# A change to a kernel

A Trainium2 kernel in raw Bass. Each change is traced through the code before it is run; then its result is given, and at the end why.

## The inputs

From the reference program:

~~~python
D_MODEL = 1024
BATCH = 1
SEQ = 512
DEPTH = 1
D_MIX = D_MODEL
MLSTM_WIDTH = D_MIX // 2
N_MLSTM_HEADS = 4
HEAD_DIM = MLSTM_WIDTH // N_MLSTM_HEADS
POOL_WIDTH = D_MIX - MLSTM_WIDTH
POOL_WINDOWS = (2, 4, 8, 16)
N_POOL_GROUPS = len(POOL_WINDOWS)
POOL_GROUP_DIM = POOL_WIDTH // N_POOL_GROUPS
CONV_WIDTH = 4
CHUNK = 64
D_FF = 2816
EPS = 1e-6
OFF_QK = 0
OFF_V = 2 * MLSTM_WIDTH
OFF_O = 3 * MLSTM_WIDTH
OFF_G = 4 * MLSTM_WIDTH
OFF_P = OFF_G + 2 * N_MLSTM_HEADS
D_IN_PROJ = OFF_P + POOL_WIDTH
kernel_name = "hymba_mlstm_pool_macaron"
_drawn_inputs = setup_inputs
def setup_inputs(seed: int = 0) -> dict:
    key = jax.random.key(seed)
    ks = jax.random.split(key, 24)
    nrm = lambda k, shape, scale: jax.random.normal(k, shape, jnp.float32) * scale
    gain = lambda k, shape: 1.0 + 0.1 * jax.random.normal(k, shape, jnp.float32)
    col_scale = jnp.ones((D_IN_PROJ,), jnp.float32).at[OFF_G:OFF_P].set(0.1)
    w_in = nrm(ks[5], (DEPTH, D_MODEL, D_IN_PROJ), D_MODEL ** -0.5) * col_scale
    b_i = nrm(ks[6], (DEPTH, N_MLSTM_HEADS), 0.1)
    b_f = jnp.linspace(3.0, 6.0, N_MLSTM_HEADS, dtype=jnp.float32)[None, :] + nrm(ks[7], (DEPTH, N_MLSTM_HEADS), 0.1)
    return {
        "x": nrm(ks[0], (BATCH, SEQ, D_MODEL), 1.0),
        "ffn1_norm": gain(ks[1], (DEPTH, D_MODEL)),
        "ffn1_w_gate": nrm(ks[2], (DEPTH, D_MODEL, D_FF), D_MODEL ** -0.5),
        "ffn1_w_up": nrm(ks[3], (DEPTH, D_MODEL, D_FF), D_MODEL ** -0.5),
        "ffn1_w_down": nrm(ks[4], (DEPTH, D_FF, D_MODEL), D_FF ** -0.5),
        "mix_norm": gain(ks[8], (DEPTH, D_MODEL)),
        "w_in": w_in,
        "b_gates": jnp.concatenate([b_i, b_f], axis=-1),
        "conv_w": nrm(ks[9], (DEPTH, CONV_WIDTH, 2 * MLSTM_WIDTH), CONV_WIDTH ** -0.5),
        "conv_b": nrm(ks[10], (DEPTH, 2 * MLSTM_WIDTH), 0.01),
        "mh_norm": gain(ks[11], (DEPTH, MLSTM_WIDTH)),
        "pool_w": nrm(ks[12], (DEPTH, N_POOL_GROUPS, POOL_GROUP_DIM, POOL_GROUP_DIM), POOL_GROUP_DIM ** -0.5),
        "pool_scale": gain(ks[13], (DEPTH, POOL_WIDTH)),
        "w_out": nrm(ks[14], (DEPTH, D_MIX, D_MODEL), D_MIX ** -0.5),
        "ffn2_norm": gain(ks[15], (DEPTH, D_MODEL)),
        "ffn2_w_gate": nrm(ks[16], (DEPTH, D_MODEL, D_FF), D_MODEL ** -0.5),
        "ffn2_w_up": nrm(ks[17], (DEPTH, D_MODEL, D_FF), D_MODEL ** -0.5),
        "ffn2_w_down": nrm(ks[18], (DEPTH, D_FF, D_MODEL), D_FF ** -0.5),
        "final_norm": gain(ks[19], (D_MODEL,)),
    }
def setup_inputs(seed=0):
    import zlib
    import numpy as np
    out = dict(_drawn_inputs(seed))
    spreads = {}
    factors = {'conv_b': 24.57}
    for name, (base, spread) in spreads.items():
        noise = np.random.default_rng([zlib.crc32(name.encode()), seed]).standard_normal(out[name].shape)
        drawn = base * np.exp(spread * noise) if base else spread * noise
        out[name] = __import__('jax').numpy.asarray(drawn.astype(out[name].dtype))
    for name, factor in factors.items():
        out[name] = (out[name] * factor).astype(out[name].dtype)
    return out
~~~

## The kernel

This version passes the check below. Parts that the changes do not touch are left out, as marked.

~~~python
from contextlib import ExitStack
import numpy as np
import concourse.bass as bass
from concourse import mybir
F32 = mybir.dt.float32
F32R = mybir.dt.float32r
I32 = mybir.dt.int32
ALU = mybir.AluOpType
ACT = mybir.ActivationFunctionType
P = 128
T = 512
D = 1024
# ... lines 13 to 15 left out
HEADS = 4
TB = T // P
# ... lines 18 to 32 left out
DN1 = UPP1 + 2 * PLAIN[0]
MIX = DN1 + DN_UNITS * KD
QK_UNIT = [MIX + i for i in (1, 2, 3, 4, 6, 7, 9, 10)]
V_UNIT = [MIX + i for i in (5, 8, 11, 12)]
O_UNIT = MIX + 13
PL_UNIT = O_UNIT + HEADS
WO_UNIT = PL_UNIT + HEADS
UPP2 = WO_UNIT + KD
DN2 = UPP2 + 2 * PLAIN[1]
N_UNITS = DN2 + DN_UNITS * KD
SUP = (N_UNITS, N_UNITS + 2 * NSP[0])
AFTER = (DN1, DN2)
N_ROWS = N_UNITS + 2 * (NSP[0] + NSP[1])
PLAIN_BANKS = ((0, 1), (2, 3), (4, 5), (6, 1))
HALF = T // 2
KH = KD // 2
PLACE = {1: 0, 5: 1, 6: 2, 2: 3, 7: 4, 4: 5, 3: 7}
T_OF = {7: 0, 6: 1, 4: 2}
STORES = ((0, 2), (2, 2), (4, 2), (6, 1), (7, 1))
FIRST_SQ = 1
WARMUPS = 5
# ... lines 54 to 60 stand in the diff
V_MH = V_CONVB + KD
V_PSC = V_MH + HEADS
V_BG = V_PSC + HEADS
V_MEAN_D = V_BG + 1
V_MEAN_H = V_MEAN_D + 1
V_INV = V_MEAN_H + 1
N_VEC = V_INV + HEADS * MAXWIN
S_OFF = {0: 0, 1: 512, 3: 896, 2: 1024}
S_COLS = 1280
def build_layer(nc, weights, pool_w, x_t, vecs, consts, out):
    ctx = ExitStack()
    with ctx:
        def sb(name, shape, dt=F32):
            return ctx.enter_context(nc.sbuf_tensor(name, shape, dt))
        def sem(name):
            return ctx.enter_context(nc.semaphore(name))
        raw = sb("raw", [P, RAWS, UNIT])
        sums = sb("sums", [P, 4, T])
        w_hi = sb("w_hi", [P, SLOTS, UNIT], F32R)
        w_lo = sb("w_lo", [P, SLOTS, UNIT], F32R)
        x = sb("x", [P, KD, T])
        xg_hi = sb("xg_hi", [P, KD, T], F32R)
        xg_lo = sb("xg_lo", [P, KD, T], F32R)
        act_hi = sb("act_hi", [P, FB, T], F32R)
        act_lo = sb("act_lo", [P, FB, T], F32R)
        QK, VB, SC, PO, PW, NM, SEL = 0, 8, 12, 15, 17, 18, 19
        work = sb("work", [P, 5, T])
        rinv = sb("rinv", [P, T])
        vec = sb("vec", [P, N_VEC])
        ident = sb("ident", [P, P])
        ones = sb("ones", [P, P])
        mask = sb("mask", [P, P])
        rcol = sb("rcol", [P, TB])
        ycol = sb("ycol", [P, TB])
        tcol = sb("tcol", [P, TB])
        bcol = sb("bcol", [P, TB])
        acol = sb("acol", [P, TB])
        qcol = sb("qcol", [P, TB])
        dcol = sb("dcol", [P, TB])
        cols = sb("cols", [P, 2 * TB * HEADS])
        emcol = sb("emcol", [P, TB * HEADS])
        em2 = sb("em2", [P, TB * HEADS])
        with ExitStack() as ffn_only:
            xe_hi = ffn_only.enter_context(nc.sbuf_tensor("xe_hi", [P, 3, KH, HALF], F32R))
            xe_lo = ffn_only.enter_context(nc.sbuf_tensor("xe_lo", [P, 3, KH, HALF], F32R))
        with ExitStack() as start_only:
# ... lines 107 to 112 stand in the diff
        g_full, u_full = work[:, 0], work[:, 1]
        g_half = (work[:, 0, 0:HALF], work[:, 0, HALF:T])
        u_half = (work[:, 1, 0:HALF], work[:, 1, HALF:T])
        p1_sb = (work[:, 2, 0:HALF], work[:, 2, HALF:T])
        p5_sb = (work[:, 3, 0:HALF], work[:, 3, HALF:T])
        u2_sb = (work[:, 4, 0:HALF], work[:, 4, HALF:T])
        b1_sb = sums[:, 1]
        tt = sums[:, 2:4].rearrange("p a n -> p (a n)")
        ps_a = ps[:, 7, 0:HALF]
        ps_b = (ps[:, 4, 0:HALF], ps[:, 5, 0:HALF])
        ps_c = (ps[:, 6, 0:HALF], ps[:, 0, 0:HALF])
# ... lines 124 to 130 stand in the diff
        pool_u = (work[:, 2], work[:, 0])
        pool_sums = ((work[:, 3], work[:, 4]), (arena[:, 0], arena[:, 1]))
        neg_m = (act_hi[0:HEADS, NM], act_lo[0:HEADS, NM])
        sel = act_hi[0:HEADS, SEL]
        p_hi = act_hi[:, SC:SC + 3].rearrange("p a n -> p (a n)")[:, 0:S_COLS]
        p_lo = act_lo[:, SC:SC + 3].rearrange("p a n -> p (a n)")[:, 0:S_COLS]
        ps_sc = ps[:, 2:5].rearrange("p a n -> p (a n)")[:, 0:S_COLS]
        ps_num, ps_col, ps_rep = ps[:, 5], ps[:, 6], ps[:, 7]
        qk_bank = (1, 4, 3)
        v_bank = (0, 7, 5, 6)
        r_bank = (2, 7, 7, 7)
        def proj_bank(i):
            return (1 + i) % 2
        raw_in = [sem(f"raw_in{i}") for i in range(RAWS)]
        x_in = [sem(f"x_in{i}") for i in range(KD)]
        first_in = [sem(f"first_in{i}") for i in range(KD)]
        vec_in, const_in, pw_in, stored = sem("vec_in"), sem("const_in"), sem("pw_in"), sem("stored")
        first_hi, first_lo = sem("first_hi"), sem("first_lo")
        early_hi, early_lo, half_used = sem("early_hi"), sem("early_lo"), sem("half_used")
        hi_made, lo_made, unit_used = sem("hi_made"), sem("lo_made"), sem("unit_used")
        x_new, xhi_made, xg_made = sem("x_new"), sem("xhi_made"), sem("xg_made")
# ... lines 152 to 169 left out
        o_scaled, o_made = sem("o_scaled"), sem("o_made")
        r_rep, r_copied, r_diag_made, e_made = sem("r_rep"), sem("r_copied"), sem("r_diag_made"), sem("e_made")
        sc_made, p_made, p_hi_made, p_split = sem("sc_made"), sem("p_made"), sem("p_hi_made"), sem("p_split")
        ks_step, ks_made = sem("ks_step"), sem("ks_made")
        num_made, sqn_made, t1_made, ms_h = sem("num_made"), sem("sqn_made"), sem("t1_made"), sem("ms_h")
        hcol_step, h_rep, hm_made = sem("hcol_step"), sem("h_rep"), sem("hm_made")
# ... lines 176 to 186 left out
        def f32(ap):
            return ap.bitcast(F32)
# ... lines 189 to 268 left out
        def _(pe):
# ... lines 270 to 306 left out
            def mean_columns(stage):
                pe.wait_ge(ssq_made, KD * (stage + 1))
                for tb in range(TB):
# ... lines 310 to 312 left out
            def replicate(stage):
                pe.wait_ge(col_step, STEPS * (stage + 1))
                spread_columns(ps_rep, range(TB)).then_inc(rep_made, 1)
# ... lines 316 to 443 left out
            def mixer():
# ... lines 445 to 456 left out
                def scores(h):
# ... lines 458 to 461 left out
                    else:
                        pe.wait_ge(p_made, h)
                    pe.wait_ge(qk_made, 2 * h + 2)
                    for S in range(TB):
                        w = T - S * P
                        keys, queries = slice(S * P, (S + 1) * P), slice(S * P, T)
                        mm = three_passes(ps_sc[:, S_OFF[S]:S_OFF[S] + w],
                                          act_hi[:, QK + 4 + h, keys], act_lo[:, QK + 4 + h, keys],
                                          act_hi[:, QK + h, queries], act_lo[:, QK + h, queries],
                                          True, True)
                    mm.then_inc(sc_made, 1)
                def values(h):
                    pe.wait_ge(p_split, h + 1)
                    if h == 0:
                        pe.wait_ge(v_made, TB)
                    else:
                        pe.wait_ge(t1_made, h)
                    for S in range(TB):
                        w = T - S * P
                        v = slice(h * P, (h + 1) * P)
# ... lines 482 to 489 stand in the diff
                def head_mean(h):
                    pe.wait_ge(sqn_made, h + 1)
                    pe.wait_ge(hcol_step, HSTEPS * h + 1)
                    for tb in range(TB):
                        mm = pe.matmul(ps_col[:, SUMW * TB + tb:SUMW * TB + tb + 1], sqn[:, tb * P:(tb + 1) * P],
                                       scalar_of(V_MEAN_H), start=True, stop=True)
                    mm.then_inc(ms_h, 1)
                def head_rep(h):
                    pe.wait_ge(hcol_step, HSTEPS * (h + 1))
                    pe.wait_ge(r_copied, min(h + 3, HEADS))
                    spread_columns(ps_rep, range(TB)).then_inc(h_rep, 1)
                def proj(i, mean_of=None, rep_of=None):
                    n = O_UNIT + i
                    if i == 1:
                        pe.wait_ge(v_made, 1)
                    elif 2 <= i < HEADS + 2:
                        pe.wait_ge(o_scaled, i - 1)
                    elif i >= HEADS + 2:
                        pe.wait_ge(pu_made, i - 1 - HEADS)
                    def before(k):
# ... lines 510 to 512 left out
                        if mean_of is not None and k == MEAN_AT[i]:
# ... lines 514 to 517 left out
                def pool_mix(i):
                    g = HEADS - 1 - i
                    if i == 0:
                        pe.wait_ge(pw_made, 1)
                        pe.wait_ge(p_made, HEADS)
# ... lines 523 to 531 left out
                for n in range(MIX + 1, O_UNIT):
# ... lines 533 to 542 left out
                    for kk in range(2):
# ... lines 544 to 546 left out
                        for tb in range(TB):
# ... lines 548 to 551 left out
                    if i == 2:
                        pe.wait_ge(cm_made, 1)
                        pe.wait_ge(u_made, 6)
                        for what in range(2):
                            rows = arena[0:HEADS, 1 if what == 0 else 3]
                            for tb in range(TB):
# ... lines 558 to 618 left out
        def _(act):
            act.preload_act_table_set("silu_and_others")
            def split_hi(k, seen, loads, first=False):
# ... lines 622 to 624 left out
                act.activation(w_hi[:, k % SLOTS], raw[:, k % RAWS], ACT.Copy).then_inc(hi_made, 1)
            def prep_x(d, stage):
# ... lines 627 to 630 left out
                if stage < 3:
                    hi = xg_hi[:, d] if stage == 1 else plain_x(d, 0)
                    act.activation(hi, x[:, d], ACT.Copy, scale=scalar_of(V_GAIN + stage * KD + d)
# ... lines 634 to 639 left out
            def terms_first(p, k):
                if k > 0:
                    act.wait_ge(t_step, 4 * (p * KH + k))
                act.activation(b1_sb, x[:, k], ACT.Copy, scale=scalar_of(V_GAIN + 2 * p * KD + k)).then_inc(b1_made, 1)
            def terms_hi(p, k):
                act.wait_ge(t_step, 4 * (p * KH + k) + 1)
                act.activation(xg_hi[:, k, HALF:T], tt[:, 0:HALF], ACT.Copy).then_inc(t_hi_made, 1)
                act.wait_ge(t_step, 4 * (p * KH + k) + 4)
                act.activation(xe_hi[:, :, k], tt[:, HALF:].rearrange("p (a n) -> p a n", n=HALF), ACT.Copy
                               ).then_inc(t_hi_made, 1)
            def own_block(p):
                act.wait_ge(xg_made, KD * 2 * p + KH)
                act.activation(xg_hi[:, 0:KH, 0:HALF], f32(act_hi[:, XP:FB, 0:HALF]), ACT.Copy).then_inc(b11_made, 1)
                act.activation(xg_lo[:, 0:KH, 0:HALF], f32(act_lo[:, XP:FB, 0:HALF]), ACT.Copy).then_inc(b11_made, 1)
            def ffn_up(base, p, stage):
                q = AFTER[p]
                def hi_of(i, s, par):
# ... lines 657 to 664 left out
                    act.activation(factor(i, par, p)[0], src, ACT.Copy).then_inc(f_hi[i], 1)
# ... lines 666 to 668 left out
                def act_high(f):
                    act.wait_ge(prod_made, f + (p * FB + 1))
                    hi = act_hi[:, bass.ds(f, 1)].rearrange("p a n -> p (a n)")
                    act.activation(hi, u_full, ACT.Copy).then_inc(act_hi_made, 1)
                def split_after(j):
# ... lines 674 to 679 left out
                    act.activation(w_hi[:, n % SLOTS], raw[:, n % RAWS], ACT.Copy).then_inc(hi_made, 1)
                def iteration(s, par, head=False, tail=False):
                    act.wait_ge(p_done[1], s + (SB[p] + 1))
                    act.activation(p1_sb[par], ps_b[par], ACT.Copy).then_inc(p1_copied, 1)
# ... lines 684 to 688 left out
                    act.activation(p5_sb[par], ps_c[par], ACT.Copy).then_inc(p5_copied, 1)
# ... lines 690 to 699 left out
                    act.activation(u2_sb[par], ps_b[par], ACT.Copy).then_inc(u2_copied, 1)
# ... lines 701 to 719 left out
                if p == 0:
# ... lines 721 to 723 left out
                    act.activation(w_hi[:, 0, 0:T], raw[:, 0, 0:T], ACT.Copy).then_inc(early_hi, 1)
# ... lines 725 to 730 left out
                    act.activation(w_hi[:, 0, T:], raw[:, 0, T:], ACT.Copy).then_inc(hi_made, 1)
# ... lines 732 to 778 left out
            def out_blocks(base, per, stage):
                for d in range(KD):
# ... lines 781 to 795 left out
                    if stage == 3:
                        act.wait_ge(sq_made, KD * stage + d - FIRST_SQ + 1)
                        act.activation(x[:, d], x[:, d], ACT.Copy, scale=scalar_of(V_GAIN + 3 * KD + d)
                                       ).then_inc(gained, 1)
            def last_gains():
                for a in range(2):
                    at = slice(a * HALF, (a + 1) * HALF)
                    act.wait_ge(last_sq, a + 1)
                    act.activation(x[:, KD - 1, at], x[:, KD - 1, at], ACT.Copy,
                                   scale=scalar_of(V_GAIN + 4 * KD - 1)).then_inc(gained, 1)
            def mixer():
                nxt = [MIX + SLOTS]
                def split_next():
                    split_hi(nxt[0], nxt[0], loads_of(nxt[0]))
                    nxt[0] += 1
                split_next()
# ... lines 812 to 814 left out
                act.activation(arena[fr, 1], arena[fr, 0], ACT.Abs, bias=vec[fr, V_BG:V_BG + 1]).then_inc(g_act, 1)
                act.wait_ge(g_act, 1)
                act.activation(arena[fr, 1], arena[fr, 1], ACT.Exp, scale=-1.0).then_inc(g_act, 1)
                act.wait_ge(g_act, 2)
                act.activation(arena[fr, 1], arena[fr, 1], ACT.Ln, bias=ones[fr, 0:1]).then_inc(g_act, 1)
                def finish_qk(i):
# ... lines 821 to 824 left out
                    act.activation(act_hi[:, QK + h + HEADS * is_k], work[:, 2 + i % 2], ACT.Copy,
                                   scale=K_SCALE if is_k else 1.0).then_inc(qk_hi_made, 1)
                def copy_r(h):
                    act.wait_ge(r_rep, h + 1)
                    if h >= 2:
                        act.wait_ge(r_diag_made, h - 1)
                    act.activation(r_all[h % 2], ps[:, r_bank[h]], ACT.Copy).then_inc(r_copied, 1)
                pending = None
                for n in range(MIX + 1, V_UNIT[2]):
# ... lines 834 to 837 left out
                            act.wait_ge(qk_made, i - 1)
                        b = i // 2 + HEADS * (i % 2)
                        act.activation(work[:, 2 + i % 2], work[:, i % 2], ACT.Identity,
                                       bias=scalar_of(V_CONVB + b), scale=scalar_of(V_CONVW + 4 * b + 3)
                                       ).then_inc(conv0, 1)
                    else:
                        finish_qk(pending)
                        pending = None
                    split_next()
                    if pending is not None:
                        finish_qk(pending)
                    pending = i if n in QK_UNIT else None
                copy_r(0)
                finish_qk(pending)
                act.wait_ge(cols_made, 2)
                act.activation(emcol[:], mcol, ACT.Exp, scale=-1.0).then_inc(cols_made, 1)
                def gate(h):
                    act.wait_ge(o_scaled, h + 1)
                    act.activation(gate_of[h % 2], gate_of[h % 2], ACT.Sigmoid).then_inc(o_made, 1)
                def weights_of(h):
# ... lines 858 to 880 stand in the diff
                        act.wait_ge(ms_h, h)
                    act.activation(sqn, ps_num, ACT.Square).then_inc(sqn_made, 1)
                def mixed_hi(h):
                    act.wait_ge(hm_made, h + 1)
                    act.activation(act_hi[:, QK + h], t1, ACT.Copy).then_inc(mix_hi_made, 1)
                def pool_hi(i):
                    act.wait_ge(pool_done, i + 1)
                    if i >= 2:
                        act.wait_ge(pm_made, i - 1)
                    act.activation(act_hi[:, PO + i % 2], pool_sums[i % 2][(HEADS - i) % 2], ACT.Copy).then_inc(pool_hi_made, 1)
                def pool_mixed_hi(i):
                    g = HEADS - 1 - i
                    act.wait_ge(pm_made, i + 1)
                    act.activation(act_hi[:, QK + HEADS + g], ps[:, 2 + i % 2], ACT.Copy,
                                   scale=scalar_of(V_PSC + g)).then_inc(pmx_hi, 1)
                weights_of(0)
                for tb in range(TB):
                    act.wait_ge(unit_used, V_UNIT[3] + 1)
                    act.activation(act_hi[:, VB + tb], ps[:, v_bank[tb]], ACT.Copy, scale=rcol[:, tb:tb + 1]
                                   ).then_inc(v_hi_made, 1)
# ... lines 901 to 927 stand in the diff
                pool_hi(0)
                split_next()
                pool_hi(1)
                pool_mixed_hi(0)
                pool_hi(2)
                split_next()
                pool_mixed_hi(1)
                pool_hi(3)
                pool_mixed_hi(2)
                pool_mixed_hi(3)
                assert nxt[0] == WO_UNIT + SLOTS
            for k in range(KD):
                act.wait_ge(first_in[k], 16)
                act.activation(first_w(w_hi, k), first4[:, k].rearrange("p (a n) -> p a n", n=P), ACT.Copy
                               ).then_inc(first_hi if k < KD - SLOTS else hi_made, 1)
                if k == 0:
                    act.wait_ge(vec_in, 16)
                prep_x(k, 0)
                if k == 0:
                    act.activation(ssq, x[:, 0], ACT.Square).then_inc(ssq_made, 1)
# ... lines 948 to 956 left out
        def _(pool):
# ... lines 958 to 961 left out
            pool.dma_start(arena[:, 4], pool_w).then_inc(pw_in, 16)
            win = 0
            for i in range(HEADS):
# ... lines 965 to 967 left out
                for s in range(g + 1):
# ... lines 969 to 973 left out
                    pool.tensor_tensor(dst[:, sh:T], src[:, sh:T], src[:, 0:T - sh], ALU.add).then_inc(win_step, 1)
# ... lines 975 to 981 left out
        def _(dve):
            def split_lo(k, seen):
                dve.wait_ge(hi_made, seen + 1)
                dve.tensor_tensor(w_lo[:, k % SLOTS], raw[:, k % RAWS], f32(w_hi[:, k % SLOTS]),
                                  ALU.subtract).then_inc(lo_made, 1)
            def split_xg(d, stage):
                dve.wait_ge(xhi_made, KD * stage + d + 1)
                hi, lo = (xg_hi[:, d], xg_lo[:, d]) if stage == 1 else (plain_x(d, 0), plain_x(d, 1))
                dve.scalar_tensor_tensor(lo, x[:, d], scalar_of(V_GAIN + stage * KD + d),
                                         f32(hi), ALU.mult, ALU.subtract).then_inc(xg_made, 1)
            def add_square(d, stage):
# ... lines 993 to 998 left out
                dve.tensor_tensor(ssq, ssq, sq[n % 2], ALU.add).then_inc(ssq_made, 1)
# ... lines 1000 to 1002 left out
            def rsqrt(step, count, c=slice(0, TB)):
                def then(ins):
                    nonlocal count
                    ins.then_inc(step, 1)
                    count += 1
                    dve.wait_ge(step, count)
                then(dve.tensor_scalar(ycol[:, c].bitcast(I32), acol[:, c].bitcast(I32), -0.5, RSQRT_SEED, ALU.mult, ALU.add))
                then(dve.scalar_tensor_tensor(tcol[:, c], ycol[:, c], -RSQRT_A, acol[:, c], ALU.mult, ALU.mult))
                then(dve.tensor_tensor(tcol[:, c], tcol[:, c], ycol[:, c], ALU.mult))
                then(dve.scalar_tensor_tensor(ycol[:, c], tcol[:, c], RSQRT_A * RSQRT_B, ycol[:, c], ALU.add, ALU.mult))
                then(dve.tensor_tensor(tcol[:, c], acol[:, c], ycol[:, c], ALU.mult))
                then(dve.tensor_tensor(tcol[:, c], tcol[:, c], ycol[:, c], ALU.mult))
                then(dve.tensor_scalar(bcol[:, c], tcol[:, c], 0.375, -1.25, ALU.mult, ALU.add))
                then(dve.tensor_tensor(bcol[:, c], bcol[:, c], tcol[:, c], ALU.mult))
                then(dve.scalar_tensor_tensor(ycol[:, c], bcol[:, c], 1.875, ycol[:, c], ALU.add, ALU.mult))
                return count
            def inverse_rms(stage, c=slice(0, TB)):
                base = STEPS * stage
                dve.wait_ge(ms_made, stage + 1)
                dve.tensor_scalar(acol[:, c], ps_rep[:, c], EPS, None, ALU.add).then_inc(col_step, 1)
# ... lines 1023 to 1031 left out
            def terms(p, k):
# ... lines 1033 to 1040 left out
                dve.tensor_tensor(t1, b12, b11, ALU.subtract).then_inc(t_step, 1)
                dve.scalar_tensor_tensor(t3, x22, far, b12, ALU.mult, ALU.subtract).then_inc(t_step, 1)
                dve.wait_ge(t_step, at + 2)
                dve.tensor_tensor(t2, t3, b11, ALU.add).then_inc(t_step, 1)
                dve.wait_ge(t_step, at + 3)
                dve.scalar_tensor_tensor(t4, x21, far, t2, ALU.mult, ALU.subtract).then_inc(t_step, 1)
            def terms_lo(p, k):
                dve.wait_ge(t_hi_made, 2 * (p * KH + k) + 1)
                dve.tensor_tensor(xg_lo[:, k, HALF:T], tt[:, 0:HALF], f32(xg_hi[:, k, HALF:T]),
                                  ALU.subtract).then_inc(te_made, 1)
                dve.wait_ge(t_step, 4 * (p * KH + k) + 4)
                dve.wait_ge(t_hi_made, 2 * (p * KH + k) + 2)
                dve.tensor_tensor(xe_lo[:, :, k], tt[:, HALF:].rearrange("p (a n) -> p a n", n=HALF),
                                  f32(xe_hi[:, :, k]), ALU.subtract).then_inc(te_made, 1)
            def ffn_up(base, p, stage):
                q = AFTER[p]
                def sum_1(s):
                    dve.wait_ge(blk_in[2], s * 16 + 16 * (SB[p] + 1))
                    dve.wait_ge(blk_in[3], s * 16 + 16 * (SB[p] + 1))
                    dve.tensor_tensor(s_sum[1], block_of(p, 2), block_of(p, 3), ALU.add).then_inc(s_made[1], 1)
                def sum_3(s, first=False):
# ... lines 1062 to 1066 left out
                    dve.tensor_tensor(s_sum[3], block_of(p, 0), block_of(p, 2), ALU.subtract).then_inc(s_made[3], 1)
                def sum_2(s):
                    dve.wait_ge(s_made[1], s + (SB[p] + 1))
                    dve.tensor_tensor(s_sum[2], s_sum[1], block_of(p, 0), ALU.subtract).then_inc(s_made[2], 1)
                def sum_4(s, first=False):
# ... lines 1072 to 1075 left out
                    dve.tensor_tensor(s_sum[4], block_of(p, 1), s_sum[2], ALU.subtract).then_inc(s_made[4], 1)
                def lo_of(i, s, par):
# ... lines 1078 to 1081 left out
                    dve.tensor_tensor(lo, src, f32(hi), ALU.subtract).then_inc(f_lo[i], 1)
                def act_low(f):
# ... lines 1084 to 1086 left out
                    dve.tensor_tensor(lo, u_full, f32(hi), ALU.subtract).then_inc(act_made, 1)
# ... lines 1088 to 1098 left out
                def gate(s, par):
                    dve.wait_ge(p_done[3], s + (SB[p] + 1))
                    dve.wait_ge(u2_copied, s + (SB[p] + 1))
                    dve.tensor_tensor(g_half[1], ps_c[par], u2_sb[par], ALU.add).then_inc(c12_made, 1)
                    dve.wait_ge(c11_made, s + (SB[p] + 1))
                    dve.wait_ge(c12_made, s + (SB[p] + 1))
                    dve.tensor_tensor(g_full, g_full, rinv[:], ALU.mult).then_inc(gate_scaled, 1)
# ... lines 1106 to 1111 left out
                def corner_11(s, par):
# ... lines 1113 to 1115 left out
                    dve.tensor_tensor(g_half[0], ps_a, p1_sb[par], ALU.add).then_inc(c11_made, 1)
                def corner_22(s, par):
# ... lines 1118 to 1120 left out
                    dve.tensor_tensor(u_half[1], ps_b[par], p5_sb[par], ALU.add).then_inc(c22_made, 1)
                def iteration(s, par, head=False, tail=False):
# ... lines 1123 to 1128 left out
                    if not head:
                        gate(s - 1, 1 - par)
# ... lines 1131 to 1150 left out
                if p == 0:
                    terms(0, 0)
                    dve.wait_ge(early_hi, 1)
                    dve.tensor_tensor(w_lo[:, 0, 0:T], raw[:, 0, 0:T], f32(w_hi[:, 0, 0:T]), ALU.subtract).then_inc(early_lo, 1)
# ... lines 1155 to 1158 left out
                    dve.tensor_tensor(w_lo[:, 0, T:], raw[:, 0, T:], f32(w_hi[:, 0, T:]), ALU.subtract).then_inc(lo_made, 1)
# ... lines 1160 to 1210 left out
                gate(NSP[p] - 1, 1)
# ... lines 1212 to 1216 left out
            def out_blocks(base, per, stage, acc_of, scaled):
                for d in range(KD if stage < 3 else KD - 1):
# ... lines 1219 to 1223 left out
                    if scaled:
                        dve.tensor_tensor(work[:, d % 2], acc_of(d), rinv[:], ALU.mult).then_inc(y_scaled, 1)
                        dve.wait_ge(y_scaled, KD * (stage == 3) + d + 1)
                        dve.scalar_tensor_tensor(x[:, d], work[:, d % 2], 0.5, x[:, d],
                                                 ALU.mult, ALU.add).then_inc(x_new, 1)
                    else:
                        dve.tensor_tensor(x[:, d], acc_of(d), x[:, d], ALU.add).then_inc(x_new, 1)
# ... lines 1231 to 1240 left out
            def mixer():
                nxt = [MIX + SLOTS]
                def split_next():
                    split_lo(nxt[0], nxt[0])
                    nxt[0] += 1
# ... lines 1246 to 1249 left out
                gsc, lf = arena[:, 0], arena[:, 2]
                def gates_in():
                    dve.tensor_tensor(arena[0:36, 0], ps[0:36, 2], rinv[0:36, :], ALU.mult).then_inc(g_dve, 1)
                    dve.wait_ge(g_dve, 1)
                    dve.tensor_scalar(lf[fr], gsc[fr], vec[fr, V_BG:V_BG + 1], 0.0, ALU.add, ALU.min).then_inc(g_dve, 1)
                    dve.tensor_scalar(gsc[R], gsc[R], vec[R, V_BG:V_BG + 1], None, ALU.add).then_inc(g_dve, 1)
                B, M, m = arena[R, 1], arena[R, 5], arena[R, 3]
                def gates_then(ins, count):
                    ins.then_inc(g_dve, 1)
                    dve.wait_ge(g_dve, count)
                def gates_first():
                    dve.wait_ge(g_dve, 3)
                    dve.wait_ge(g_act, 3)
                    gates_then(dve.tensor_tensor(lf[fr], lf[fr], arena[fr, 1], ALU.subtract), 4)
                    gates_then(dve.tensor_copy(lf[R], lf[fr]), 5)
                    gates_then(dve.tensor_tensor_scan(B, lf[R], lf[R], 0.0, ALU.add, ALU.min), 6)
                    gates_then(dve.tensor_tensor(B, gsc[R], B, ALU.subtract), 7)
                def gates_second():
                    gates_then(dve.tensor_tensor_scan(M, B, B, 0.0, ALU.max, ALU.max), 8)
                    gates_then(dve.tensor_scalar(neg_m[0], M, -1.0, None, ALU.mult), 9)
                    dve.scalar_tensor_tensor(neg_m[1], M, -1.0, f32(neg_m[0]), ALU.mult, ALU.subtract)
                    for h in range(HEADS):
                        dve.tensor_scalar(sel[:, h * P:(h + 1) * P], ones[R, :], ident[R, h:h + 1], None, ALU.mult)
                    dve.tensor_tensor_scan(m, lf[R], gsc[R], 0.0, ALU.add, ALU.max).then_inc(cm_made, 1)
                def taps(i):
# ... lines 1275 to 1278 left out
                    for back in range(1, 4):
                        ins = dve.scalar_tensor_tensor(a[:, back:T], u[:, 0:T - back],
                                                       scalar_of(V_CONVW + 4 * b + 3 - back), a[:, back:T],
                                                       ALU.mult, ALU.add)
                        if back < 3:
                            ins.then_inc(conv_step, 1)
                            dve.wait_ge(conv_step, 2 * i + back)
                    ins.then_inc(conv_done, 1)
                def qk_lo(i):
                    b = i // 2 + HEADS * (i % 2)
                    dve.wait_ge(qk_hi_made, i + 1)
                    dve.scalar_tensor_tensor(act_lo[:, QK + b], work[:, 2 + i % 2], K_SCALE if i % 2 else 1.0,
                                             f32(act_hi[:, QK + b]), ALU.mult, ALU.subtract).then_inc(qk_made, 1)
                def diagonal(h):
                    dve.wait_ge(r_copied, h + 1)
                    if h >= 1:
                        dve.wait_ge(e_made, h)
                    dve.tensor_tensor(r_diag.rearrange("p (a n) -> p a n", n=P),
                                      r_all[h % 2].rearrange("p (a n) -> p a n", n=P),
                                      mask[:].unsqueeze(1).broadcast_to([P, TB, P]), ALU.add).then_inc(r_diag_made, 1)
                gates_in()
                split_next()
                pending = None
                for n in range(MIX + 1, V_UNIT[2]):
# ... lines 1303 to 1308 left out
                    if n < QK_UNIT[7]:
                        split_next()
                        if pending is not None:
                            qk_lo(pending)
                    pending = i if n in QK_UNIT else None
                    if n == V_UNIT[0]:
                        gates_first()
                    if n == V_UNIT[1]:
                        gates_second()
                dve.wait_ge(cols_made, 1)
                dve.tensor_copy(cols[:], ps[:, 3, 0:2 * TB * HEADS]).then_inc(cols_made, 1)
                taps(7)
                qk_lo(6)
                diagonal(0)
                split_next()
                qk_lo(7)
                dve.wait_ge(cols_made, 3)
                dve.scalar_tensor_tensor(em2[:], emcol[:], EPS, emcol[:], ALU.mult, ALU.mult).then_inc(cols_made, 1)
                def gate(h):
                    dve.wait_ge(unit_used, O_UNIT + h + 1)
                    dve.tensor_tensor(gate_of[h % 2], ps[:, proj_bank(h)], rinv[:], ALU.mult).then_inc(o_scaled, 1)
# ... lines 1330 to 1340 stand in the diff
                    def then(ins):
                        nonlocal count
                        ins.then_inc(hcol_step, 1)
                        count += 1
                        dve.wait_ge(hcol_step, count)
                    then(dve.tensor_copy(qcol[:], ps_col[:, 0:SUMW * TB:SUMW]))
                    then(dve.scalar_tensor_tensor(dcol[:], qcol[:], EPS, qcol[:], ALU.mult, ALU.mult))
                    if h == 0:
                        dve.wait_ge(cols_made, 4)
                    then(dve.tensor_tensor(dcol[:], dcol[:], em2[:, h:16:4], ALU.max))
                def head_product(h):
                    dve.wait_ge(sqn_made, h + 1)
                    dve.wait_ge(o_made, h + 1)
                    if h >= 1:
                        dve.wait_ge(mix_made, h)
                    dve.scalar_tensor_tensor(t1, ps_num, scalar_of(V_MH + h), gate_of[h % 2],
                                             ALU.mult, ALU.mult).then_inc(t1_made, 1)
                def head_rsqrt(h):
                    count = HSTEPS * h + 3
                    dve.wait_ge(ms_h, h + 1)
                    dve.scalar_tensor_tensor(acol[:], ps_col[:, SUMW * TB:SUMW * TB + TB], TINY, dcol[:],
                                             ALU.add, ALU.add).then_inc(hcol_step, 1)
                    dve.wait_ge(hcol_step, count + 1)
# ... lines 1364 to 1369 stand in the diff
                    dve.wait_ge(mix_hi_made, h + 1)
                    dve.tensor_tensor(act_lo[:, QK + h], t1, f32(act_hi[:, QK + h]),
                                      ALU.subtract).then_inc(mix_made, 1)
                def pool_in(i):
                    dve.wait_ge(unit_used, PL_UNIT + i + 1)
                    dve.tensor_tensor(pool_u[i % 2], ps[:, proj_bank(HEADS + i)], rinv[:], ALU.mult).then_inc(pu_made, 1)
                def pool_mean(i):
                    g = HEADS - 1 - i
                    u, s, dst = pool_u[i % 2], pool_sums[i % 2][g % 2], pool_sums[i % 2][(g + 1) % 2]
                    dve.wait_ge(win_step, sum(HEADS - k for k in range(i + 1)))
                    dve.wait_ge(pu_made, i + 1)
                    inv = vec[:, V_INV + MAXWIN * g:V_INV + MAXWIN * (g + 1)]
                    dve.tensor_tensor(dst[:, 0:MAXWIN], s[:, 0:MAXWIN], inv, ALU.mult).then_inc(pool_step, 1)
                    dve.scalar_tensor_tensor(dst[:, MAXWIN:T], s[:, MAXWIN:T], 1.0 / WINDOWS[g], u[:, MAXWIN:T],
                                             ALU.mult, ALU.subtract)
                    dve.wait_ge(pool_step, i + 1)
                    dve.tensor_tensor(dst[:, 0:MAXWIN], dst[:, 0:MAXWIN], u[:, 0:MAXWIN],
                                      ALU.subtract).then_inc(pool_done, 1)
                def pool_lo(i):
                    dve.wait_ge(pool_done, i + 1)
                    dve.wait_ge(pool_hi_made, i + 1)
                    dve.tensor_tensor(act_lo[:, PO + i % 2], pool_sums[i % 2][(HEADS - i) % 2],
                                      f32(act_hi[:, PO + i % 2]), ALU.subtract).then_inc(pool_made, 1)
                def pool_mixed_lo(i):
                    g = HEADS - 1 - i
                    dve.wait_ge(pmx_hi, i + 1)
                    dve.scalar_tensor_tensor(act_lo[:, QK + HEADS + g], ps[:, 2 + i % 2], scalar_of(V_PSC + g),
                                             f32(act_hi[:, QK + HEADS + g]), ALU.mult, ALU.subtract
                                             ).then_inc(pmx_made, 1)
                def keys_of(h):
# ... lines 1400 to 1412 stand in the diff
                for tb in range(TB):
                    dve.wait_ge(v_hi_made, tb + 1)
# ... lines 1415 to 1456 stand in the diff
                split_next()
                mixed(HEADS - 1)
                mixed_lo(HEADS - 1)
                pool_in(1)
                split_next()
                pool_mean(0)
                pool_lo(0)
                pool_in(2)
                split_next()
                pool_mean(1)
                pool_lo(1)
                pool_mixed_lo(0)
                pool_mean(2)
                pool_lo(2)
                pool_in(3)
                split_next()
                pool_mixed_lo(1)
                pool_mean(3)
                pool_lo(3)
                pool_mixed_lo(2)
# ... lines 1477 to 1479 left out
            def last_block():
                d = KD - 1
                for a in range(2):
# ... lines 1483 to 1486 left out
                    dve.scalar_tensor_tensor(x[:, d, at], work[:, 0, at], 0.5, x[:, d, at],
                                             ALU.mult, ALU.add).then_inc(last_x, 1)
# ... lines 1489 to 1503 left out
            for k in range(KD):
                dve.wait_ge(*((first_hi, k + 1) if k < KD - SLOTS else (hi_made, k - KD + SLOTS + 1)))
                dve.tensor_tensor(first_w(w_lo, k), first4[:, k].rearrange("p (a n) -> p a n", n=P), f32(first_w(w_hi, k)),
                                  ALU.subtract).then_inc(first_lo if k < KD - SLOTS else lo_made, 1)
# ... lines 1508 to 1527 left out
def kernel(**inputs):
# ... lines 1529 to 1531 left out
    def ffn(p, plain):
        gate, up = _blocks(a[p + "_w_gate"][0]), _blocks(a[p + "_w_up"][0])
        both = np.stack([gate, up], 1).reshape(2 * FB, P, UNIT)
# ... lines 1535 to 1584 left out
~~~

## The check

Each version is built for the chip and then run in the instruction-level simulator with its race detector on. The run must end, and the outputs must be finite and agree with the reference within bounds. A version can fail by a data race, a semaphore race, a deadlock, NaN or inf, wrong values, a read of memory that it has not written, or a refusal by the build. The simulator fills memory that was never written with NaN and refuses most reads of bytes that still belong to an earlier tile.

## Change 1, to the kernel above

~~~diff
--- before.py
+++ after.py
@@ -54,7 +54,7 @@
 SUMW = 64
 STEPS = 10
 HSTEPS = STEPS + 3
-MEAN_AT = (4, 5, 5, 3, 4)
+MEAN_AT = (4, 5, 3, 3, 3)
 V_GAIN = 0
 V_CONVW = V_GAIN + 4 * KD
 V_CONVB = V_CONVW + 4 * KD
@@ -107,6 +107,7 @@
             first4 = start_only.enter_context(nc.sbuf_tensor("first4", [P, KD, T], F32))
         arena = sb("arena", [P, 6, T])
         key_sum = sb("key_sum", [P, T])
+        probs_odd = sb("probs_odd", [P, S_COLS])
         ps = ctx.enter_context(nc.psum_tensor("ps", [P, 8, T], F32))
         ccol, mcol = cols[:, 0:TB * HEADS], cols[:, TB * HEADS:]
         s_sum = {1: sums[:, 0], 2: sums[:, 1], 3: sums[:, 2], 4: sums[:, 3]}
@@ -124,7 +125,7 @@
         XP = FB - KH
         sq, ssq = (work[:, 2], work[:, 3]), work[:, 4]
         zeros = sums[:, 0]
-        probs = arena[:, 0:3].rearrange("p a n -> p (a n)")[:, 0:S_COLS]
+        probs = (arena[:, 0:3].rearrange("p a n -> p (a n)")[:, 0:S_COLS], probs_odd[:])
         r_diag, t1, sqn = arena[:, 3], arena[:, 4], arena[:, 5]
         r_all = (work[:, 4], work[:, 3])
         gate_of = (work[:, 0], work[:, 1])
@@ -482,8 +483,8 @@
                         at = slice(S_OFF[S], S_OFF[S] + w)
                         three_passes(ps_num[:, S * P:T], act_hi[:, VB + S, v], act_lo[:, VB + S, v],
                                           p_hi[:, at], p_lo[:, at], S == 0, S == TB - 1)
-                        if S == 0:
-                            pe.wait_ge(ks_made, h + 1)
+                    pe.wait_ge(ks_made, h + 1)
+                    for S in range(TB):
                         mm = pe.matmul(ps_col[:, SUMW * S:SUMW * (S + 1)], key_sum[:, S * P:(S + 1) * P],
                                        ones[:, 0:SUMW], start=True, stop=True)
                     mm.then_inc(num_made, 1)
@@ -858,23 +859,24 @@
                     act.wait_ge(r_copied, h + 1)
                     if h == 0:
                         act.wait_ge(cols_made, 2)
-                    else:
-                        act.wait_ge(p_split, h)
-                        act.wait_ge(ks_made, h)
+                    if h >= 2:
+                        act.wait_ge(p_split, h - 1)
+                        act.wait_ge(ks_made, h - 1)
+                    at_h = probs[h % 2]
                     for S in range(TB - 1):
-                        act.activation(probs[:, S_OFF[S] + P:S_OFF[S] + T - S * P],
+                        act.activation(at_h[:, S_OFF[S] + P:S_OFF[S] + T - S * P],
                                        r_all[h % 2][:, (S + 1) * P:T], ACT.Exp,
                                        bias=ccol[:, 4 * S + h:4 * S + h + 1])
                     act.wait_ge(r_diag_made, h + 1)
                     for S in range(TB):
-                        ins = act.activation(probs[:, S_OFF[S]:S_OFF[S] + P], r_diag[:, S * P:(S + 1) * P],
+                        ins = act.activation(at_h[:, S_OFF[S]:S_OFF[S] + P], r_diag[:, S * P:(S + 1) * P],
                                              ACT.Exp, bias=ccol[:, 4 * S + h:4 * S + h + 1])
                     ins.then_inc(e_made, 1)
                 def probs_hi(h):
                     act.wait_ge(p_made, h + 1)
                     if h >= 1:
                         act.wait_ge(num_made, h)
-                    act.activation(p_hi, probs, ACT.Copy).then_inc(p_hi_made, 1)
+                    act.activation(p_hi, probs[h % 2], ACT.Copy).then_inc(p_hi_made, 1)
                 def square_num(h):
                     act.wait_ge(num_made, h + 1)
                     if h >= 1:
@@ -901,27 +903,26 @@
                 probs_hi(0)
                 act.wait_ge(qk_made, 2 * HEADS)
                 copy_r(1)
+                weights_of(1)
                 split_next()
                 split_next()
                 act.wait_ge(pw_in, 16)
                 act.activation(act_hi[:, PW], arena[:, 4], ACT.Copy).then_inc(pw_hi_made, 1)
-                weights_of(1)
-                for h in range(HEADS):
-                    if h:
-                        if h + 1 < HEADS:
-                            copy_r(h + 1)
-                        probs_hi(h)
-                        if h == 1:
-                            split_next()
-                    else:
-                        square_num(0)
-                    if 1 <= h < HEADS - 1:
+                gate(0)
+                for h in range(1, HEADS):
+                    if h >= 2:
+                        mixed_hi(h - 2)
+                    square_num(h - 1)
+                    probs_hi(h)
+                    if h + 1 < HEADS:
+                        copy_r(h + 1)
                         weights_of(h + 1)
+                    split_next()
+                    if h == 1:
+                        split_next()
                     gate(h)
-                    if h:
-                        split_next()
-                        mixed_hi(h - 1)
-                        square_num(h)
+                mixed_hi(HEADS - 2)
+                square_num(HEADS - 1)
                 split_next()
                 mixed_hi(HEADS - 1)
                 split_next()
@@ -1330,11 +1331,11 @@
                 def probs_of(h):
                     dve.wait_ge(sc_made, h + 1)
                     dve.wait_ge(e_made, h + 1)
-                    dve.tensor_tensor(probs, probs, ps_sc, ALU.mult).then_inc(p_made, 1)
+                    dve.tensor_tensor(probs[h % 2], probs[h % 2], ps_sc, ALU.mult).then_inc(p_made, 1)
                 def probs_lo(h):
                     dve.wait_ge(p_made, h + 1)
                     dve.wait_ge(p_hi_made, h + 1)
-                    dve.tensor_tensor(p_lo, probs, f32(p_hi), ALU.subtract).then_inc(p_split, 1)
+                    dve.tensor_tensor(p_lo, probs[h % 2], f32(p_hi), ALU.subtract).then_inc(p_split, 1)
                 def head_columns(h):
                     dve.wait_ge(num_made, h + 1)
                     count = HSTEPS * h
@@ -1364,6 +1365,7 @@
                     rsqrt(hcol_step, count + 1)
                 def mixed(h):
                     dve.wait_ge(h_rep, h + 1)
+                    dve.wait_ge(t1_made, h + 1)
                     dve.tensor_tensor(t1, t1, ps_rep, ALU.mult).then_inc(hm_made, 1)
                 def mixed_lo(h):
                     dve.wait_ge(hm_made, h + 1)
@@ -1400,13 +1402,14 @@
                     dve.wait_ge(p_made, h + 1)
                     if h >= 1:
                         dve.wait_ge(num_made, h)
-                    dve.tensor_copy(key_sum[:, 0:P], probs[:, 0:P])
-                    dve.tensor_tensor(key_sum[:, P:T], probs[:, P:T], probs[:, S_OFF[1]:S_OFF[1] + 3 * P],
+                    at_h = probs[h % 2]
+                    dve.tensor_copy(key_sum[:, 0:P], at_h[:, 0:P])
+                    dve.tensor_tensor(key_sum[:, P:T], at_h[:, P:T], at_h[:, S_OFF[1]:S_OFF[1] + 3 * P],
                                       ALU.add).then_inc(ks_step, 1)
                     for S in (2, 3):
                         dve.wait_ge(ks_step, (TB - 2) * h + S - 1)
                         add = dve.tensor_tensor(key_sum[:, S * P:T], key_sum[:, S * P:T],
-                                                probs[:, S_OFF[S]:S_OFF[S] + T - S * P], ALU.add)
+                                                at_h[:, S_OFF[S]:S_OFF[S] + T - S * P], ALU.add)
                         add.then_inc(ks_step if S == 2 else ks_made, 1)
                 probs_of(0)
                 keys_of(0)
@@ -1415,42 +1418,32 @@
                     dve.scalar_tensor_tensor(act_lo[:, VB + tb], ps[:, v_bank[tb]], rcol[:, tb:tb + 1],
                                              f32(act_hi[:, VB + tb]), ALU.mult, ALU.subtract).then_inc(v_made, 1)
                 probs_lo(0)
+                diagonal(1)
                 split_next()
-                diagonal(1)
                 split_next()
                 dve.wait_ge(pw_hi_made, 1)
                 dve.tensor_tensor(act_lo[:, PW], arena[:, 4], f32(act_hi[:, PW]), ALU.subtract).then_inc(pw_made, 1)
-                for h in range(HEADS):
-                    if h:
-                        head_product(h - 1)
-                        if h % 2 == 1:
-                            head_rsqrt(h - 1)
-                            probs_lo(h)
-                        else:
-                            probs_lo(h)
-                            head_rsqrt(h - 1)
+                probs_of(1)
+                gate(0)
+                head_columns(0)
+                for h in range(1, HEADS):
+                    if h >= 2:
+                        mixed_lo(h - 2)
+                    keys_of(h)
+                    if h + 1 < HEADS:
+                        diagonal(h + 1)
+                    head_rsqrt(h - 1)
+                    probs_lo(h)
+                    head_product(h - 1)
                     if h == 1:
-                        diagonal(2)
                         split_next()
-                    if h == 2:
-                        diagonal(3)
                     gate(h)
-                    if h == 0:
-                        head_columns(0)
-                    if h == 1:
-                        mixed(0)
                     if h + 1 < HEADS:
                         probs_of(h + 1)
-                        keys_of(h + 1)
-                    if h == 1:
-                        head_columns(1)
-                    if h >= 2:
-                        mixed(h - 1)
-                    if h:
-                        split_next()
-                        mixed_lo(h - 1)
-                    if h >= 2:
-                        head_columns(h)
+                    mixed(h - 1)
+                    split_next()
+                    head_columns(h)
+                mixed_lo(HEADS - 2)
                 head_product(HEADS - 1)
                 head_rsqrt(HEADS - 1)
                 pool_in(0)
~~~

### Trace

1. Hunks in order.
 - `MEAN_AT` changes entries 2 and 4: where `head_mean` falls inside `proj`.
 - `probs_odd`, `[P, 1280]` F32, is added, and `probs` becomes a pair (arena rows 0 to 2, `probs_odd`).
 - `values`: the `ks_made` wait and the four key-sum matmuls into `ps_col` (bank 6) move behind the `ps_num` (bank 5) loop.
 - `weights_of`, `probs_hi`, `probs_of`, `probs_lo` and `keys_of` index `probs[h % 2]`. The reuse waits become `p_split` and `ks_made` at h-1, for h >= 2.
 - The ACT mixer order changes.
 - `mixed` gains a `t1_made` wait.
 - The DVE mixer order changes.

2. Space. `xe_hi` and `xe_lo` take 3*4*256*4 = 12288 bytes each and their stack closes before `arena` is allocated. `arena` (12288), `key_sum` (2048) and `probs_odd` (5120) total 19456, inside the 24576 already needed there. The peak does not grow if the allocator reuses closed space, as the layout intends. `probs_odd` then lies on `xe_lo` and the end of `first4`. Its first writer, `weights_of(1)`, stands behind `r_copied` 2 and `r_diag_made` 2, long after those readers. FFN2's `terms_lo` writes `xe_lo` on DVE after ACT `t_hi_made`, itself later than `probs_hi(3)`.

3. Is every column of `probs_odd` written before its read? The off-diagonal writes cover [128,512), [640,896), [1152,1280) for S=0,1,2. The diagonals cover 0, 512, 896 and 1024, each 128 wide. All 1280 are covered, and `e_made` follows. `probs_of(1)` waits `e_made` 2. Closed.

4. Buffer reuse. `weights_of(2)` overwrites the even buffer after `p_split` >= 1 and `ks_made` >= 1: `probs_lo(0)` and `keys_of(0)` are done, and `probs_lo(0)` itself waited `p_hi_made` 1. `weights_of(3)` waits 2 and 2 for head 1. At h=1 no earlier head used the odd buffer. `p_hi` and `p_lo` keep their `num_made` >= h gate.

5. `values`. `mm` is now the last key matmul and carries `num_made`. The skill's TensorE page says matmuls complete in program order, so it covers `ps_num` too. `key_sum` is read only after `ks_made` h+1. Do the later writes to `ps_col` overtake the read in `head_rsqrt(h-1)`? `values(h)` opens with `p_split` >= h+1. On DVE `head_rsqrt(h-1)` stands before `probs_lo(h)` and waits for its own `hcol_step`. Closed for h=1,2,3.

6. `hcol_step`. `head_columns(0)` gives 1,2,3 and `head_rsqrt(0)` gives 4 plus nine, 13. `head_columns(1)` starts at 13, and the order columns(h), rsqrt(h), columns(h+1) holds throughout. The last rsqrt reaches 52. `ks_step` waits stay 2h+1 and 2h+2.

7. `t1`. `head_product(1)` waits `mix_made` 1, from `mixed_lo(0)` at the start of trip 2. `head_product(3)` waits 3, and `mixed_lo(2)` stands before it. `mixed(h)` now waits `t1_made` h+1, needed because the product follows the rsqrt. `head_product(0)` overwrites arena row 4 after `pw_hi_made` and DVE's own read. `values(h)` waits `t1_made` h before reusing bank 5, and the product waited `sqn_made`, so both engines have left that bank.

8. `ps_rep`, bank 7. `head_rep(1)` needs `hcol_step` 26, whose rsqrt follows `mixed_lo(0)` with its `hm_made` 1 wait. `head_rep(2)` follows `mixed_lo(1)` and `head_rep(3)` follows `mixed_lo(2)`. `copy_r(3)` also reads bank 7. The PE write of r for head 3 and its waits are left out. DVE previously issued `mixed(0)` before `probs_of(2)`; now `probs_of(2)` comes first. If that write leaned on `p_made` 3 alone it would lose its order; no printed line shows that. It remains an exposure.

9. Splits. ACT has 2, then 2 in trip 1 and 1 each in trips 2 and 3: six, as before. DVE has 2+2+1+1 = six. The final assert on `nxt[0]` is unaffected.

10. Deadlock, start. ACT runs `copy_r(1)`, then `weights_of(1)` needing `r_diag_made` 2. DVE reaches `diagonal(1)` after `probs_lo(0)`, which needs only `p_hi_made` 1, before that on ACT. `probs_of(1)` needs `scores(1)`, which waits `p_made` 1 and `qk_made` 4, both early. It now stands before `gate(0)` and `head_columns(0)`. A cycle would need PE to place `head_mean(0)` or `proj(2)` before `scores(1)`. That PE order is left out and cannot be settled.

11. Trip h=1. DVE `keys_of(1)` has `p_made` 2 and `num_made` 1. `diagonal(2)` needs `r_copied` 3: ACT passes `square_num(0)`, `probs_hi(1)`, then `copy_r(2)`. Can PE's r for head 2 sit behind `values(1)`, which needs the later `probs_lo(1)`? The old ACT did `copy_r(2)` before `probs_hi(1)`, so the passing order already had it ahead of `values(1)`. `head_rsqrt(0)` needs `ms_h` 1, from `sqn_made` 1 and `hcol_step` 1, both produced. `head_product(0)` needs `o_made` 1, from ACT `gate(0)` before the loop. `head_rep(0)` needs `r_copied` 3, issued before the ACT splits that may wait on `proj(1)`. No cycle there.

12. Trip h=2. `diagonal(3)` needs `r_copied` 4. ACT before it needs `hm_made` 1, `num_made` 2 and `p_made` 3; DVE has issued `mixed(0)`, `probs_lo(1)`, `head_product(0)` and `probs_of(2)`. The old ACT put `copy_r(3)` before `probs_hi(2)`, hence ahead of `values(2)`, and `head_rep(1)` itself waits `r_copied` 4. `weights_of(3)` waits `p_split` 2 and `ks_made` 2, already given. Last trip: `keys_of(3)`, `head_rsqrt(2)`, `probs_lo(3)` meet `probs_hi(3)` after `square_num(2)`; neither waits on a later item. ACT `mixed_hi(2)` after `gate(3)` meets DVE `mixed(2)` after `gate(3)`.

13. `gate_of` and the pool. `gate(2)` on DVE overwrites `work[:, 0]` after `head_product(0)`, whose `t1_made` the `mixed(0)` wait has covered. `gate(3)` is likewise behind product 1. Pool windows on arena rows 0 and 1 now meet only head 2's readers, earlier than before. Their waits are left out.

14. Weighing. The riskiest new access is the overlapped write of head h+1's exponentials, closed by alternation and `p_split`/`ks_made` h-1. All printed counts agree. What stays open includes hidden PE order around `scores(1)` and r for head 3, and the Pool waits left out in step 13. The forecast is a pass, with a deadlock or a bank 7 race as the residual risk.

Verdict before the run: it passes the check (chance of passing: 71 in 100).

### Result

The version passed the check. It also gave the right result on a Trainium2 chip.

## Why change 1 passed

A near version failed with a data race:

~~~text
RaceCondition: Single-core race (core 0)
READ(arena) without proper synchronization with prior op WRITE(arena) which is DVE instruction #578, but this READ is only synchronized with DVE instructions through #576.
Prior Instruction I-5459 : DVE TensorScalarPtr wait:S[o_made]>=1 out=[dt.float32@arena_set+2048:[[3072, 128], [1, 512]]] in=[dt.float32@ps_set+2560:[[4096, 128], [1, 512]], dt.float32@vec_set+72:[[147, 128], [1, 1]], dt.float32@work_set:[[2560, 128], [1, 512]]] op0=AluOpType.mult reverse0=False op1=AluOpType.mult reverse1=False apply_transpose=False is_tensor_scalar_addr=False is_scalar_tensor_tensor=True is_tensor_tensor_scan=False negate_second_output=False  update:S[t1_made]++1
[cut]
~~~

From that version to this one:

~~~diff
--- before.py
+++ after.py
@@ -1366,4 +1366,5 @@
                 def mixed(h):
                     dve.wait_ge(h_rep, h + 1)
+                    dve.wait_ge(t1_made, h + 1)
                     dve.tensor_tensor(t1, t1, ps_rep, ALU.mult).then_inc(hm_made, 1)
                 def mixed_lo(h):
~~~

The easiest place to break was `t1`, arena row 4. In the new DVE loop `head_rsqrt(h - 1)` and `probs_lo(h)` come before `head_product(h - 1)`, which writes `t1`; `mixed(h - 1)` then reads it. `mixed` waits on `h_rep`, and `head_rep` waits on `hcol_step` at `HSTEPS * (h + 1)`. In the old order the product came before the rsqrt, so the rsqrt's completed steps also covered the product. In the new order `hcol_step` reaches 13 for head 0 without covering it, because the product is issued later. `dve.wait_ge(t1_made, h + 1)` restores the order.

The near version lacks only that wait. Its message names the prior write: `I-5459`, DVE #578, output `arena_set+2048` (row 4), inputs from bank 5, `vec_set+72` and `work_set`, waiting `o_made>=1` and raising `t1_made`. That is `head_product(0)`. The reader is not named. It is likely `mixed(0)`, synchronized only through #576, likely the end of the rsqrt chain.

The rule that on DVE a same-engine read after a write without proper synchronization is a race comes from the message. The skill's VectorE page agrees that the DRAIN does not make such a read safe. The chip result shown is for the passing version; the near version on a chip is not run.

The trace in hindsight. The forecast was right, and step 7 decided it: the new `t1_made` wait is needed "because the product follows the rsqrt". Step 14 named the alternating `probs` write as riskiest, while the near run points to `t1`.

Step 2 is false in part: "Its first writer, `weights_of(1)`, stands behind `r_copied` 2 and `r_diag_made` 2". The first, off-diagonal writes are issued after `r_copied` 2 but before the `r_diag_made` wait; only the diagonal writes follow both.

Steps 8, 10 and 13 left doubts resting on omitted PE and Pool lines. The pass settles that no deadlock and no bank 7 or pool race was reported in the simulator. Steps 11 and 12 inferred the hidden PE order from the old ACT order.

To carry over. When a reorder moves a write on one engine behind the step chain that a later reader's wait depends on, check that the reader, even on the same engine, has a wait covering that write itself.
